# A change to a kernel

A Trainium2 kernel in raw Bass. Each change is traced through the code before it is run; then its result is given, and at the end why.

## The inputs

From the reference program:

~~~python
D_MODEL = 1024
BATCH = 1
SEQ = 1024
DEPTH = 2
GRID_W = 64
CTX_LEN = 256
HEAD_DIM = 64
GROUP_HEADS = 4
GROUP_WIDTH = GROUP_HEADS * HEAD_DIM
N_MIXERS = 4
MIX_WIDTH = N_MIXERS * GROUP_WIDTH
KV_HEADS = 2
KV_GROUPS = GROUP_HEADS // KV_HEADS
KV_WIDTH = KV_HEADS * HEAD_DIM
GDN_CONV = 3
GDN_CHUNK = 64
HGRN_CHUNK = 16
Q_BLOCK = 128
WINDOW = 128
ROPE_THETA = 10000.0
D_FF = 2816
FFN_CONV = 3
N_MOD = 6
EPS = 1e-6
NEG = -1e30
F32 = jnp.float32
IN_SIZES = (
    3 * GROUP_WIDTH,
    GROUP_WIDTH,
    2 * GROUP_HEADS,
    2 * GROUP_HEADS,
    GROUP_WIDTH,
    2 * KV_WIDTH,
    GROUP_WIDTH,
    2 * KV_WIDTH,
    GROUP_WIDTH,
    2 * GROUP_WIDTH,
    GROUP_WIDTH,
    GROUP_WIDTH,
)
IN_WIDTH = sum(IN_SIZES)
kernel_name = 'hybrid_parallel_heads_dit_block'
_drawn_inputs = setup_inputs
def setup_inputs(seed: int = 0) -> dict:
    key = jax.random.key(seed)
    ks = jax.random.split(key, 25)
    def normal(k, shape, scale):
        return jax.random.normal(k, shape, F32) * scale
    def gain(k, shape):
        return 1.0 + 0.05 * jax.random.normal(k, shape, F32)
    dt = jnp.exp(jax.random.uniform(ks[14], (DEPTH, 2, GROUP_HEADS), F32, math.log(1e-3), math.log(1e-1)))
    return {
        'x': normal(ks[0], (BATCH, SEQ, D_MODEL), 1.0),
        'c': normal(ks[1], (BATCH, D_MODEL), 1.0),
        'ctx': normal(ks[2], (BATCH, CTX_LEN, D_MODEL), 1.0),
        'c_ctx': normal(ks[3], (D_MODEL,), 1.0),
        'ada_w': normal(ks[4], (DEPTH, D_MODEL, N_MOD * D_MODEL), D_MODEL ** -0.5),
        'ada_b': normal(ks[5], (DEPTH, N_MOD * D_MODEL), 0.02),
        'norm_pre_mix': gain(ks[6], (DEPTH, D_MODEL)),
        'norm_post_mix': gain(ks[7], (DEPTH, D_MODEL)),
        'norm_pre_ffn': gain(ks[8], (DEPTH, D_MODEL)),
        'norm_post_ffn': gain(ks[9], (DEPTH, D_MODEL)),
        'w_in': normal(ks[10], (DEPTH, D_MODEL, IN_WIDTH), D_MODEL ** -0.5),
        'w_out': normal(ks[11], (DEPTH, MIX_WIDTH, D_MODEL), MIX_WIDTH ** -0.5),
        'gdn_conv_w': normal(ks[12], (DEPTH, GDN_CONV, 3 * GROUP_WIDTH), GDN_CONV ** -0.5),
        'gdn_a_log': jnp.log(jax.random.uniform(ks[13], (DEPTH, 2, GROUP_HEADS), F32, 1.0, 16.0)),
        'gdn_dt_bias': dt + jnp.log(-jnp.expm1(-dt)),
        'gdn_norm': gain(ks[15], (DEPTH, HEAD_DIM)),
        'attn_q_norm': gain(ks[16], (DEPTH, HEAD_DIM)),
        'attn_k_norm': gain(ks[17], (DEPTH, HEAD_DIM)),
        'swa_sink': normal(ks[18], (DEPTH, GROUP_HEADS), 0.5),
        'hgrn_lb_raw': normal(ks[19], (DEPTH, 2, GROUP_WIDTH), 0.5),
        'hgrn_norm': gain(ks[20], (DEPTH, HEAD_DIM)),
        'ffn_w_up': normal(ks[21], (DEPTH, D_MODEL, 2 * D_FF), D_MODEL ** -0.5),
        'ffn_conv_w': normal(ks[22], (DEPTH, FFN_CONV, 2 * D_FF), FFN_CONV ** -0.5),
        'ffn_conv_b': normal(ks[23], (DEPTH, 2 * D_FF), 0.02),
        'ffn_w_down': normal(ks[24], (DEPTH, D_FF, D_MODEL), D_FF ** -0.5),
    }
def setup_inputs(seed=0):
    import zlib
    import numpy as np
    out = dict(_drawn_inputs(seed))
    spreads = {}
    factors = {'gdn_norm': 2.953,
     'attn_q_norm': 8.0,
     'attn_k_norm': 8.0,
     'swa_sink': 59.076,
     'hgrn_lb_raw': 7.213,
     'hgrn_norm': 2.904,
     'ffn_conv_b': 4.096}
    for name, (base, spread) in spreads.items():
        noise = np.random.default_rng([zlib.crc32(name.encode()), seed]).standard_normal(out[name].shape)
        drawn = base * np.exp(spread * noise) if base else spread * noise
        out[name] = jnp.asarray(drawn.astype(out[name].dtype))
    for name, factor in factors.items():
        out[name] = (out[name] * factor).astype(out[name].dtype)
    return out
~~~

## The kernel

This version passes the check below. Parts that the changes do not touch are left out, as marked.

~~~python
from contextlib import ExitStack
import numpy as np
import concourse.bass as bass
from concourse import mybir
ALU = mybir.AluOpType
ACT = mybir.ActivationFunctionType
F32 = mybir.dt.float32
F32R = mybir.dt.float32r
U32 = mybir.dt.uint32
BF16 = mybir.dt.bfloat16
AX_X = mybir.AxisListType.X
P = 128
D_MODEL = 1024
SEQ = 1024
CTX = 256
T = SEQ + CTX
DEPTH = 2
HD = 64
H = 4
KD = D_MODEL // P
NT = T // P
# ... lines 22 to 33 left out
N_IN = 27
# ... lines 35 to 49 left out
V_SINK = V_LB + DEPTH * 4
# ... lines 51 to 103 left out
class Chip:
    def __init__(self, nc):
        self.nc = nc
        self.count = 0
# ... lines 108 to 113 left out
    def sb(self, stack, name, shape, dt=F32, side=None):
        return stack.enter_context(self.nc.sbuf_tensor(f"{name}_{self.count}", shape, dt, side=side))
    def twin(self, stack, name, shape):
        whole = self.sb(stack, name, shape)
        offset = self.nc.sbuf_base - 4 * int(np.prod(shape[1:]))
        return whole, self.nc.alloc_sbuf_tensor_at(f"{name}_rest_{self.count}", shape, F32R, offset=offset)
    def banks(self, stack, name, n):
        return stack.enter_context(self.nc.psum_tensor(f"{name}_{self.count}", [P, n * 512], F32))
    def sem(self, stack, name):
        return stack.enter_context(self.nc.semaphore(f"{name}_{self.count}"))
    def sems(self, stack, name, n):
        return [self.sem(stack, f"{name}{i}") for i in range(n)]
    def mark(self, name):
        if name not in self.lent:
            if len(self.lent) == len(self.marks):
                self.marks.append(Mark(self.sem(self.whole, f"mark{len(self.marks)}")))
            self.lent[name] = self.marks[len(self.lent)]
        return self.lent[name]
# ... lines 132 to 143 left out
        self.sem, self.base = sem, 0
    def at(self, n):
        return self.base + n
def load_phase(k, a):
    with k.phase() as st:
        own_a, vecs_dve, diff_act, own_v = (k.sem(st, s) for s in ("own_a", "vecs_dve", "diff_act", "own_v"))
        vecs_in, x_in = k.sem(st, "vecs_in"), k.sem(st, "x_in")
        with k.nc.Block() as block:
# ... lines 152 to 162 left out
            def _(act):
# ... lines 164 to 166 left out
                for l in range(DEPTH):
                    act.activation(k.all_sink[:, l], k.all_vecs[:, l, V_SINK:V_SINK + H], ACT.Copy,
                                   scale=-float(HD ** 0.5))
# ... lines 170 to 220 left out
    act.activation(out, sums, ACT.Ln, scale=1.0 / width, bias=k.eps[:, 0:1]).then_inc(own, 1)
    act.wait_ge(own, 1)
    act.sem_inc(own, -1)
    act.activation(out, out, ACT.Exp, scale=-0.5).then_inc(own, 1)
    act.wait_ge(own, 1)
    act.sem_inc(own, -1)
class Norm:
    def __init__(self, k, st, n, m_shift, m_scale, sq, acc, r, ps, spill=None, ada=None):
# ... lines 229 to 236 left out
        self.cond_done, self.ada_done, self.rows_done, self.turned = (
            k.mark(s) for s in ("ada_cond", "ada_done", "ada_rows", "ada_turned"))
# ... lines 239 to 291 left out
    def rest(self, eng, t, ready):
        k, n = self.k, self.n
        eng.tensor_tensor(k.lo[:, t, 0:n], k.h[:, t, 0:n], k.hi[:, t, 0:n].bitcast(F32), ALU.subtract)\
            .then_inc(ready, 1)
    def vector(self, dve, between):
# ... lines 297 to 333 left out
        def scale(t):
            dve.tensor_tensor(k.h[:, t, 0:n], k.xT[:, t, 0:n], self.ps[:, 0:n], ALU.mult).then_inc(self.scaled, 1)
        def rest(t):
            dve.wait_ge(self.hi_dve, 1)
            dve.sem_inc(self.hi_dve, -1)
            self.rest(dve, t, self.odd_pe)
# ... lines 340 to 394 left out
def input_projection_phase(k, a, layer):
    with k.phase() as st:
# ... lines 397 to 399 left out
        out = k.sb(st, "rows", [P, 2, T])
# ... lines 401 to 417 left out
        if layer == 0:
            early = k.h[:, :, :].rearrange("p t n -> p (t n)").rearrange("p (i c) -> p i c", c=2 * D_MODEL)
            late = ada_w[:, :, :, :].rearrange("p s n c -> p s (n c)")
            extra = k.banks(st, "ada_sums", 2)
# ... lines 422 to 659 left out
        for m, count in ((sq_done, 2), (sum_done, 2 * segments), (ln_done, 3), (root_done, 3), (gain_done, 0 if z_loaded else 2), (gated_done, 2),
                         (closed, 2)):
# ... lines 662 to 740 left out
def gdn_mixer_phase(k, qkv, bg_rows, out, with_ctx):
    with k.phase() as st:
# ... lines 743 to 753 left out
        last = [bg_rows[:, 2 * P * d:2 * P * (d + 1)].rearrange("q (r a f) -> q r a f", r=2, a=2) for d in range(2)]
# ... lines 755 to 763 left out
        after = k.sb(st, "after", [P, 2, NT, H])
# ... lines 765 to 840 left out
        with k.nc.Block() as block:
            @block.tensor
            def _(pe):
# ... lines 844 to 1069 left out
                def outputs_from_chunk(b, s, d):
# ... lines 1071 to 1079 left out
                    for a in both:
                        for p in both:
                            at = 2 * P * d + P * a + HD * r
                            mm = pe.matmul(O[half[p], at:at + HD], vn[d][half[r], p, a, :],
                                           attn[d][b % 3][half[r], 2 * a + p, :], start=False, stop=True,
                                           skip_group_check=True)
# ... lines 1086 to 1146 left out
            def _(act):
# ... lines 1148 to 1209 left out
                def key_solve(i):
# ... lines 1211 to 1215 left out
                    act.activation(wtn[:, :, :, :].rearrange("q d a t -> q (d a t)"), DT[:, :], ACT.Copy,
                                   scale=-1.0).then_inc(w_copied.sem, 1)
# ... lines 1218 to 1497 left out
def hgrn_mixer_phase(k, o, with_ctx):
    with k.phase() as st:
# ... lines 1500 to 1514 left out
        turned = [k.banks(st, f"turn{s}", 1) for s in range(2)]
        both = range(2)
        half = [slice(0, HD), slice(HD, P)]
        blocks = NT if with_ctx else SEQ // P
# ... lines 1519 to 1555 left out
        index = {e: m for m, e in enumerate(events)}
# ... lines 1557 to 1599 left out
        with k.nc.Block() as block:
# ... lines 1601 to 1615 left out
            def _(act):
                def gates(a, d):
# ... lines 1618 to 1620 left out
                    act.activation(kk[:, a, d, :], raw[:, d, :], ACT.Sigmoid, scale=-1.0).then_inc(sig_done.sem, 1)
# ... lines 1622 to 1676 left out
            def _(dve):
                def rows(a):
                    for d in both:
                        u = 2 * d + a
                        one_less = k.lb[:, 4 + u:5 + u]
                        dve.wait_ge(sig_done.sem, sig_done.at(2 * a + d + 1))
                        dve.tensor_scalar(kk[:, a, d, :], kk[:, a, d, :], one_less, None, ALU.mult)
                        dve.tensor_scalar(f[:, u, :], f[:, u, :], one_less, k.lb[:, u:u + 1], ALU.mult, ALU.add)\
                            .then_inc(rows_done.sem, 1)
# ... lines 1686 to 1799 left out
            def _(pool):
                def scale(a, l, g):
# ... lines 1802 to 1826 left out
            def _(pe):
# ... lines 1828 to 1880 left out
                def within_chunks(a, g):
# ... lines 1882 to 1885 left out
                    for c in range(c0, c0 + w):
                        for r in both:
                            for p in both:
                                at = 512 * r + HD * (c - c0)
                                mm = pe.matmul(place[half[p], at:at + HD], vt[half[r], a, c, half[p]],
                                               attn[half[r], a, p, c, :], start=(c == c0), stop=False,
                                               skip_group_check=True)
# ... lines 1893 to 1952 left out
        for m, count in ((sig_done, 4), (rows_done, 4), (clear_done, 1), (masks_done, 1), (zero_done, 1),
                         (diag_in, 4), (started, 2), (queries_scaled, 24), (diag_done, 2 * len(widths)), (diag_read, 2 * len(widths)),
                         (step_done, 24), (lv_done, 24), (dve_merged, 20), (act_merged, 4), (turn_done, 18),
                         (turn_taken, 18), (add_done, 8), (tots_done, 12), (chunk_part, 4), (gathered, 24), (out_done, 4), (out_added, 4), (wide_done, 2)):
# ... lines 1957 to 1964 left out
class DeltaQueriesAhead:
# ... lines 1966 to 1969 left out
    def load(self, eng):
        k = self.k
        for j in range(2):
            eng.dma_start(k.oT[:, j, :], k.rows[T_GDN[j]]).then_inc(k.delta_ahead[j].sem, 16)
        eng.dma_start(self.raw, k.rows[T_BETA][0:HD]).then_inc(k.gates_ahead.sem, 16)
    def rope(self, dve, n, i):
# ... lines 1976 to 1979 left out
        elif (n, i) == (2, 4):
            dve.wait_ge(k.minus_ahead.sem, k.minus_ahead.at(1))
            dve.tensor_tensor(soft, soft, lin, ALU.subtract).then_inc(k.less_ahead.sem, 1)
# ... lines 1983 to 1993 left out
    def gates(self, act, n, i):
        k = self.k
        if (n, i) == (1, 3):
            act.wait_ge(k.gates_ahead.sem, k.gates_ahead.at(16))
            act.activation(self.lin[self.used], self.raw[self.used], ACT.Copy, scale=-1.0).then_inc(k.lin_ahead.sem, 1)
# ... lines 1999 to 2002 left out
        elif (n, i) == (3, 3):
            act.wait_ge(k.less_ahead.sem, k.less_ahead.at(1))
            act.activation(self.soft[self.used], self.soft[self.used], ACT.Exp).then_inc(k.exp_ahead.sem, 1)
# ... lines 2006 to 2008 left out
        elif (n, i) == (6, 3):
            act.wait_ge(k.sum_ahead.sem, k.sum_ahead.at(1))
            act.activation(self.raw[0:2 * H], self.lin[0:2 * H], ACT.Exp, scale=-1.0).then_inc(k.beta_ahead.sem, 1)
    def close(self):
        k = self.k
        k.gates_ahead.base += 16
        k.lin_ahead.base += 2
# ... lines 2016 to 2022 stand in the diff
        self.k, self.tiles, self.x, self.swapped, self.v = k, tiles, x, swapped, v
    def load(self, eng, tail=None):
        k = self.k
        for j in range(3):
            rows = k.rows[self.tiles[j]]
            if tail is not None and j == 2:
                tail.copies(eng)
# ... lines 2030 to 2036 stand in the diff
    def rope(self, dve, n, i):
        k, j = self.k, n - 2
        if not 0 <= j < 3:
# ... lines 2040 to 2049 left out
        elif i == 8:
            dve.wait_ge(k.sin_ahead.sem, k.sin_ahead.at(j + 1))
            dve.wait_ge(k.cos_ahead.sem, k.cos_ahead.at(j + 1))
            dve.tensor_tensor(x, x, swapped, ALU.add).then_inc(k.roped_ahead.sem, 1)
# ... lines 2054 to 2062 left out
def attention_rows_phase(k, rows, normed, extra, QA, QB, KA, KB, VO):
    with k.phase() as st:
# ... lines 2065 to 2078 left out
        ready = roped if normed else k.roped_ahead
        hi_pool = k.mark("hi_pool")
        def wait_rounded(eng, e, g):
            if e:
# ... lines 2083 to 2088 stand in the diff
                if normed:
                    rows.load_values(sp)
                for g in range(2):
                    sp.wait_ge(hi_done.sem, hi_done.at(1 + g))
                    sp.dma_start(KB[own_rows[g], g, :].bitcast(F32), KA[own_rows[g], g, :].bitcast(F32)).then_inc(dup_in.sem, 16)
                for e in range(1 if normed else 2):
                    for g in range(2):
                        wait_rounded(sp, e, g)
                        sp.dma_start(QA[far_rows[g], 2 * g + e, :].bitcast(F32),
                                     QA[own_rows[g], 2 * g + e, :].bitcast(F32)).then_inc(dup_in.sem, 16)
                sp.wait_ge(dup_in.sem, dup_in.at(4 * 16 if normed else 6 * 16))
            @block.scalar
            def _(act):
# ... lines 2102 to 2106 left out
                def factor(j):
# ... lines 2108 to 2111 left out
                    act.activation(r[j], r[j], ACT.Exp, scale=-0.5).then_inc(root_done.sem, 1)
                def values():
                    act.wait_ge(vt_done.sem, vt_done.at(1))
                    for g in range(2):
                        act.activation(VO[:, g, :, 0:HD],
                                       ps[1][:, 0:T].rearrange("p (c f) -> p c f", f=P)[:, :, HD * g:HD * (g + 1)],
                                       ACT.Copy).then_inc(vo_done.sem, 1)
                def context(j):
                    act.wait_ge(sq_done.sem, sq_done.at(j + 1))
                    act.activation(x[j][:, SEQ:T], x[j][:, SEQ:T], ACT.Copy, scale=k.vec(gains[j])).then_inc(context_done.sem, 1)
# ... lines 2122 to 2132 left out
                for g in range(2):
                    act.activation(KA[own_rows[g], g, :], x[0][own_rows[g], :], ACT.Copy).then_inc(hi_done.sem, 1)
                act.wait_ge(ready.sem, ready.at(2))
                for g in range(2):
                    act.activation(QA[own_rows[g], 2 * g, :], x[1][own_rows[g], :], ACT.Copy).then_inc(hi_done.sem, 1)
                values()
            @block.vector
            def _(dve):
# ... lines 2141 to 2158 left out
                def rest_of_keys():
                    for g in range(2):
                        dve.wait_ge(hi_done.sem, hi_done.at(g + 1))
                        dve.tensor_tensor(KA[far_rows[g], g, :], x[0][own_rows[g], :],
                                          KA[own_rows[g], g, :].bitcast(F32), ALU.subtract).then_inc(lo_dve.sem, 1)
                def rest_of_queries(e):
                    for g in range(2):
                        wait_rounded(dve, e, g)
                        dve.tensor_tensor(QB[own_rows[g], 2 * g + e, :], x[1 + e][own_rows[g], :],
                                          QA[own_rows[g], 2 * g + e, :].bitcast(F32), ALU.subtract).then_inc(lo_dve.sem, 1)
# ... lines 2169 to 2191 left out
            def _(pool):
                def zero_queries(g):
                    return pool.memset(QB[far_rows[g], 2 * g:2 * g + 2, :].bitcast(F32), 0.0)
                if normed:
                    pool.memset(VO[:, :, :, HD:P], 1.0).then_inc(zero_done.sem, 1)
                    for g in range(2):
# ... lines 2198 to 2201 left out
                        pool.memset(KB[far_rows[g], g, :].bitcast(F32), 0.0).then_inc(zero_done.sem, 1)
                        pool.wait_ge(zero_done.sem, zero_done.at(4 * g + 3))
                        pool.memset(KB[one:one + 1, g, :].bitcast(F32), 1.0).then_inc(zero_done.sem, 1)
                        pool.wait_ge(zero_done.sem, zero_done.at(4 * g + 4))
# ... lines 2206 to 2211 stand in the diff
                    for g in range(2):
                        zero_queries(g).then_inc(zero_done.sem, 1)
                        pool.wait_ge(zero_done.sem, zero_done.at(g + 1))
            @block.tensor
# ... lines 2216 to 2233 left out
        rows.close()
        if normed:
            for m in (sq_done, sums_done, ln_done, root_done, context_done, roped, sin_done, cos_done, added):
                m.base += 3
        else:
            rows.close_rope()
            hi_pool.base += 2
# ... lines 2241 to 2246 stand in the diff
        self.own = [slice(HD * g, HD * (g + 1)) for g in range(2)]
        self.far = [slice(HD * (1 - g), HD * (2 - g)) for g in range(2)]
    def rounded(self, act, n, i):
        if n or i > 1:
            return
        act.activation(self.QA[self.own[i], 2 * i + 1, :], self.x[self.own[i], :], ACT.Copy).then_inc(self.k.tail_hi.sem, 1)
    def rests(self, dve, n, i):
# ... lines 2254 to 2257 left out
        dve.tensor_tensor(self.QB[self.own[g], 2 * g + 1, :], self.x[self.own[g], :],
                          self.QA[self.own[g], 2 * g + 1, :].bitcast(F32), ALU.subtract).then_inc(k.tail_lo.sem, 1)
    def copies(self, eng):
        k = self.k
        for g in range(2):
            eng.wait_ge(k.tail_hi.sem, k.tail_hi.at(g + 1))
            eng.dma_start(self.QA[self.far[g], 2 * g + 1, :].bitcast(F32), self.QA[self.own[g], 2 * g + 1, :].bitcast(F32))\
                .then_inc(k.tail_dup.sem, 16)
        eng.wait_ge(k.tail_lo.sem, k.tail_lo.at(2))
# ... lines 2267 to 2275 left out
        self.g, self.heads, self.first, self.width = g, heads, first, width
        self.units, self.maxima = units, maxima
def query_blocks(window, with_ctx):
    near_ctx = SEQ // P
    blocks = []
    for b in range(2):
        for h in (0, 2, 1, 3):
            q0 = 512 * b
            if not window:
                units = [[(j, h, q0, 512, 0, 0, ())] for j in (8, 9, 0, 1, 2, 3, 4, 5, 6, 7)]
                maxima = [(h, q0 + P * i, [(lo, n, lo) for lo, n in SEGS], (), 0, T) for i in range(4)]
            else:
                units = [[(near_ctx + j, h, q0, 512, 0, 0, ())] for j in range(2)]
                def piece(key, at):
# ... lines 2290 to 2297 left out
                for c in range(4 * b, 4 * b + 4):
                    lo, hi = max(c - 1, 0), min(c + 1, 7)
                    w = P * (hi + 1 - lo)
                    near, at_ctx, first, end = (1024, 768, 768, 1024 + w) if c % 2 and len(blocks) > 1 else (512 - w, 512, 512 - w, 768)
                    bands = (((near, 1),) if c > 0 else ()) + (((near + P * (c + 1 - lo), 2),) if c < 7 else ())
                    maxima.append((h, P * c, [(P * lo, w, near), (SEQ, CTX, at_ctx)], bands, first, end))
            blocks.append(Queries(h // 2, [h], q0, 512, units, maxima))
    if with_ctx:
        for g in range(2):
            units = [[(near_ctx + j, 2 * g + x, SEQ, CTX, CTX * x, CTX * x, ()) for x in range(2)] for j in range(2)]
            maxima = [(2 * g + x, SEQ + P * i, [(SEQ, CTX, 512 + 512 * i)], (), 512 + 512 * i, 768 + 512 * i)
# ... lines 2309 to 2321 stand in the diff
        outs = [spare[:, 512 * s:512 * s + 512] for s in range(2)]
        mrow = spare[:, 1024:1536]
# ... lines 2324 to 2329 stand in the diff
        count = len(blocks)
        first_unit = [sum(len(b.units) for b in blocks[:n]) for n in range(count + 1)]
        scale = HD ** -0.5
        far = [HD * (1 - g) for g in range(2)]
        def scores_of(n, p):
            return spare if p % 2 and n < (2 if window else 1) else scores
        def maxima_after(n, i):
            last = len(blocks[n].units) - 1
# ... lines 2338 to 2355 stand in the diff
                if tail is not None:
# ... lines 2357 to 2363 stand in the diff
                    h, q, keys, bands, lo, hi = blocks[n].maxima[p]
                    g = blocks[n].g
                    if tail is not None and (n, p) == (2, 0):
                        tail.wait(pe)
                    place = scores_of(n, p)
                    taken, shared = 4 * n + p, window and n > 1
                    if shared or n < (2 if window else 1):
# ... lines 2371 to 2384 left out
                def max_rows(n):
                    g = blocks[n].g
                    pe.wait_ge(neg_done.sem, neg_done.at(n + 1))
                    if n:
                        pe.wait_ge(mlo_done.sem, mlo_done.at(n))
                    if n and window:
                        pe.wait_ge(sink_done.sem, sink_done.at(n))
                    for p in range(4):
                        mm = pe.matmul(mrow[far[g]:far[g] + HD, p * P:(p + 1) * P],
                                       negm[:, n % 3, p:p + 1].to_broadcast([P, HD]), k.const(C_IDENT),
                                       start=True, stop=True)
                    mm.then_inc(mrow_done.sem, 1)
                def products(n, i):
                    g, u = blocks[n].g, first_unit[n] + i
# ... lines 2399 to 2404 stand in the diff
                        pe.matmul(turned[u % 2][:, at:at + w], KA[:, g, cols], QA[:, h, q:q + w],
                                  start=True, stop=False)
                        mm = pe.matmul(turned[u % 2][:, at:at + w], KB[:, g, cols], QB[:, h, q:q + w],
                                       start=False, stop=True)
                        for b_at, which in bands:
                            mm = pe.matmul(turned[u % 2][:, b_at:b_at + P], masks[:, 0, :], masks[:, which, :],
                                           start=False, stop=True, skip_group_check=True)
                    mm.then_inc(s2_done.sem, 1)
                def values(n, i):
                    g, u = blocks[n].g, first_unit[n] + i
                    if i == 0 and n >= 2:
# ... lines 2416 to 2426 stand in the diff
                    maximum(0, p)
                if window:
                    for p in range(2):
                        maximum(1, p)
# ... lines 2431 to 2449 stand in the diff
                    u = first_unit[n] + i
                    w = sum(piece[3] for piece in blocks[n].units[i])
# ... lines 2452 to 2457 stand in the diff
                    b = blocks[n]
                    o = far[b.g]
                    act.wait_ge(mrow_done.sem, mrow_done.at(n + 1))
                    place = QB[o:o + HD, b.heads[0]:b.heads[0] + len(b.heads), b.first:b.first + b.width]
                    act.activation(place, mrow[o:o + HD, 0:512].rearrange("p (a f) -> p a f", f=b.width), ACT.Copy)\
                        .then_inc(mhi_done.sem, 1)
                    if window:
                        if n >= 3:
                            act.wait_ge(den_done.sem, den_done.at(n - 2))
                        for e, h in enumerate(b.heads):
                            at = slice(e * b.width, (e + 1) * b.width)
                            ins = act.activation(sinks[HD:P, n % 3, at], mrow[o:o + HD, at], ACT.Exp,
                                                 scale=scale, bias=k.vecs[o:o + HD, V_SINK + h:V_SINK + h + 1])
                        ins.then_inc(sink_done.sem, 1)
                def inverse(n):
# ... lines 2473 to 2475 left out
                    else:
                        act.wait_ge(pv_done.sem, pv_done.at(first_unit[n + 1]))
                        if n >= 2:
                            act.wait_ge(out_done.sem, out_done.at(n - 1))
                        sums = outs[n % 2][HD:P, 0:512]
# ... lines 2481 to 2502 stand in the diff
                        if tail is not None:
                            tail.rounded(act, n, i)
                inverse(count - 1)
            @block.vector
            def _(dve):
                def maximum(n, p):
                    lo, hi = blocks[n].maxima[p][4:6]
# ... lines 2510 to 2524 left out
                def rows(n):
                    b = blocks[n]
                    o = far[b.g]
                    place = QB[o + 32:o + HD, b.heads[0]:b.heads[0] + len(b.heads), b.first:b.first + b.width]
                    dve.wait_ge(mhi_done.sem, mhi_done.at(n + 1))
                    if window:
                        dve.wait_ge(sink_done.sem, sink_done.at(n + 1))
                    dve.tensor_tensor(place, mrow[o + 32:o + HD, 0:512].rearrange("p (a f) -> p a f", f=b.width),
                                      place.bitcast(F32), ALU.subtract).then_inc(mlo_done.sem, 1)
                def denominator(n):
                    if window:
                        dve.wait_ge(pv_done.sem, pv_done.at(first_unit[n + 1]))
# ... lines 2537 to 2539 left out
                def output(n):
                    b = blocks[n]
                    dve.wait_ge(share_done.sem, share_done.at(n + 1))
                    for e, h in enumerate(b.heads):
                        at = slice(e * b.width, (e + 1) * b.width)
                        ins = dve.tensor_tensor(
# ... lines 2546 to 2551 stand in the diff
                    for p in range(2):
                        maximum(1, p)
# ... lines 2554 to 2565 stand in the diff
                            output(n - 1)
                        ahead.rope(dve, n, i)
                        if tail is not None:
                            tail.rests(dve, n, i)
                denominator(count - 1)
                output(count - 1)
                dve.wait_ge(out_done.sem, out_done.at(count))
        for m in (mrow_done, mhi_done, mlo_done, neg_done, log_done, share_done, out_done):
            m.base += count
        for m in (s1_done, max_done):
            m.base += 4 * count
        for m in (s2_done, prob_done, pv_done):
            m.base += first_unit[count]
# ... lines 2579 to 2584 stand in the diff
def load_attention_ahead(k, a, sp):
    sp.dma_start(k.table[:, :], a["consts"][:, N_MIX:NC]).then_inc(k.table_ahead.sem, 16)
    full_rows(k, None).load(sp)
def attention_groups(k, a, with_ctx):
# ... lines 2589 to 2604 stand in the diff
        k.delta = DeltaQueriesAhead(k)
        attention_phase(k, QA, QB, KA, KB, VO, 4, True, with_ctx, k.delta)
        k.table_ahead.base += 16
class Refresh:
# ... lines 2609 to 2617 left out
    def mark(self, name):
        return self.k.mark(name)
# ... lines 2620 to 2662 left out
    def exp1(self, act, s):
# ... lines 2664 to 2666 left out
        act.activation(self.r1[:, 0:w], self.r1[:, 0:w], ACT.Exp, scale=-0.5).then_inc(r1_done.sem, 1)
# ... lines 2668 to 2720 left out
    def exp2(self, act, s):
        ln2_done, r2_done = self.mark("ln2_done"), self.mark("r2_done")
        act.wait_ge(ln2_done.sem, ln2_done.at(s + 1))
        act.activation(self.factor2_of(s), self.factor2_of(s), ACT.Exp, scale=-0.5).then_inc(r2_done.sem, 1)
# ... lines 2725 to 2735 left out
    def lower(self, dve, s, t):
        hi_done, lo_done = self.mark("hi_done"), self.mark("lo_done")
        dve.wait_ge(hi_done.sem, hi_done.at(8 * s + t + 1))
        dve.scalar_tensor_tensor(self.k.lo[:, t, self.cols(s)], self.k.h[:, t, self.cols(s)],
                                 self.mod(self.m_shift, s, t), self.k.hi[:, t, self.cols(s)].bitcast(F32),
                                 ALU.add, ALU.subtract).then_inc(lo_done.sem, 1)
# ... lines 2742 to 2755 left out
def mix_out_ffn_phase(k, a, layer, n):
    with k.phase() as st:
        f = k.xT
        segs = ([(SEQ, n - SEQ)] if n > SEQ else []) + [(0, 512), (512, 512)]
        last = len(segs) - 1
# ... lines 2761 to 2777 left out
        def over(name, shape, offset, dt=F32):
# ... lines 2779 to 2859 left out
        def sync_group(sp, j, first=False, last=False):
# ... lines 2861 to 2917 left out
        def round_up(act, s):
            act.wait_ge(wu_in[s], 16)
            act.sem_inc(wu_in[s], -16)
            act.activation(wu_hi[:, s], wu_raw[:, s], ACT.Copy).then_inc(own["act"], 1)
# ... lines 2922 to 2924 left out
        def round_down(act, hi=wd_hi, raw=wd_raw):
            for u in range(FG):
                act.wait_ge(wd_in[u], 16)
                act.sem_inc(wd_in[u], -16)
                act.activation(hi[:, u], raw[:, u], ACT.Copy).then_inc(own["act"], 1)
# ... lines 2930 to 2932 left out
        def centre(act, j, u, s):
# ... lines 2934 to 2938 left out
            act.activation(k.taps[:, s, 0:4], k.vecs[:, bass.ds(V_FCONV + s * KF + j * FG + u, 4, 2 * KF)],
                           ACT.Copy).then_inc(own["act"], 1)
# ... lines 2941 to 2947 left out
        def scalar_group(act, j, parity, first=False, last=False):
            for u in range(FG):
# ... lines 2950 to 2966 left out
                act.activation(g_hi[:, parity, u, 0:n], g_whole[:, parity, u, 0:n], ACT.Copy).then_inc(own["act"], 1)
# ... lines 2968 to 2988 left out
        def vector_down(dve, first=False, last_group=False):
# ... lines 2990 to 3073 left out
        def pool_group(pool, parity, first=False, last=False):
# ... lines 3075 to 3098 left out
        with k.nc.Block() as block:
# ... lines 3100 to 3127 left out
            def _(pe):
                for i, (s, p, t) in enumerate(instances):
# ... lines 3130 to 3132 left out
                    def halves(u):
# ... lines 3134 to 3366 left out
        for m, count in ((x_closed, KD - len(by_pool)), (x_closed_pool, len(by_pool)), (fmod_done, KD), (f_done, KD), (fsq_done, KD), (facc_done, KD - 3), (fsum_done, 1), (fln_done, 1),
                         (froot_done, 1), (fscaled, KD)):
# ... lines 3369 to 3372 left out
        for m, count in ((w_hi_done, len(loads)), (w_lo_done, len(loads)), (o_hi_done, end), (o_lo_done, end),
                         (out_done, end), (evicted, end), (spilled, 16 * (last + 1))):
            m.base += count
def build(nc, a):
    k = Chip(nc)
    with ExitStack() as st:
        k.whole = st
        k.rows = nc.dram_tensor("rows", (N_IN, P, T), F32).ap()
# ... lines 3381 to 3393 left out
        k.sin_ahead, k.cos_ahead, k.roped_ahead = (Mark(k.sem(st, m)) for m in "sin_ahead cos_ahead roped_ahead".split())
# ... lines 3395 to 3406 left out
        for layer in range(DEPTH):
            with_ctx = layer < DEPTH - 1
# ... lines 3409 to 3431 left out
def layouts(x, c, ctx, c_ctx, ada_w, ada_b, norm_pre_mix, norm_post_mix, norm_pre_ffn, norm_post_ffn,
# ... lines 3433 to 3451 left out
    for l in range(DEPTH):
        w = w_in[l]
        qkv_z, beta, a, rest = w[:, :1024], w[:, 1024:1032], w[:, 1032:1040], w[:, 1040:].copy()
        for at in (0, 512):
            q = rest[:, at:at + 256].reshape(-1, H, HD)[:, heads]
            rest[:, at:at + 256] = q.reshape(-1, 256)
        last = np.zeros((D_MODEL, P), w.dtype)
# ... lines 3459 to 3496 left out
~~~

## The check

Each version is built for the chip and then run in the instruction-level simulator with its race detector on. The run must end, and the outputs must be finite and agree with the reference within bounds. A version can fail by a data race, a semaphore race, a deadlock, NaN or inf, wrong values, a read of memory that it has not written, or a refusal by the build. The simulator fills memory that was never written with NaN and refuses most reads of bytes that still belong to an earlier tile.

## Change 1, to the kernel above

~~~diff
--- before.py
+++ after.py
@@ -2016,7 +2016,7 @@
         for m in (k.minus_ahead, k.less_ahead, k.plus_ahead, k.exp_ahead, k.log_ahead, k.sum_ahead, k.decay_ahead,
                   k.beta_ahead):
             m.base += 1
-    def load_values(self, eng):
+    def load_values(self, eng, behind_rope=False):
         pass
 class RowsAhead:
     def __init__(self, k, tiles, x, swapped, v):
@@ -2030,7 +2030,9 @@
             eng.dma_start(self.x[j], rows).then_inc(k.x_ahead[j].sem, 16)
             for e in range(2):
                 eng.dma_start(self.swapped[j][e:P:2, 0:SEQ], rows[1 - e:P:2, 0:SEQ]).then_inc(k.swapped_ahead[j].sem, 16)
-    def load_values(self, eng):
+    def load_values(self, eng, behind_rope=False):
+        if behind_rope:
+            eng.wait_ge(self.k.roped_ahead.sem, self.k.roped_ahead.at(1))
         eng.dma_start(self.v, self.k.rows[self.tiles[3]]).then_inc(self.k.v_ahead.sem, 16)
     def gates(self, act, n, i):
         pass
@@ -2083,6 +2085,7 @@
                 eng.wait_ge(hi_pool.sem, hi_pool.at(1 + g))
             else:
                 eng.wait_ge(hi_done.sem, hi_done.at(3 + 2 * e + g))
+        ones_done = k.mark("ones_done")
         with k.nc.Block() as block:
             @block.sync
             def _(sp):
@@ -2206,6 +2209,8 @@
                         pool.memset(KB[one + 32:one + 33, g, :].bitcast(F32), 1.0).then_inc(zero_done.sem, 1)
                     pool.wait_ge(zero_done.sem, zero_done.at(9))
                 else:
+                    pool.memset(VO[:, :, :, HD:P], 1.0).then_inc(ones_done.sem, 1)
+                    pool.wait_ge(ones_done.sem, ones_done.at(1))
                     pool.wait_ge(k.roped_ahead.sem, k.roped_ahead.at(3))
                     for g in range(2):
                         pool.tensor_copy(QA[own_rows[g], 2 * g + 1, :], x[2][own_rows[g], :]).then_inc(hi_pool.sem, 1)
@@ -2241,6 +2246,7 @@
         for m, n in ((vt_done, 1), (vo_done, 2), (hi_done, 4), (lo_dve, 4 if normed else 6),
                      (dup_in, 64 if normed else 96), (zero_done, 9 if normed else 2)):
             m.base += n
+        ones_done.base += 0 if normed else 1
 class LastQueries:
     def __init__(self, k, x, QA, QB):
         self.k, self.x, self.QA, self.QB = k, x, QA, QB
@@ -2309,13 +2315,18 @@
                       for x in range(2) for i in range(2)]
             blocks.append(Queries(g, [2 * g, 2 * g + 1], SEQ, CTX, units, maxima))
     return blocks
-def attention_phase(k, QA, QB, KA, KB, VO, oT_tile, window, with_ctx, ahead=None, tail=None):
+def attention_phase(k, QA, QB, KA, KB, VO, oT_tile, window, with_ctx, ahead=None, tail=None, halves=None):
     with k.phase() as st:
         masks = k.sb(st, "masks", [P, 3, P], F32R)
-        prob = k.sb(st, "prob", [P, 3, 512])
+        prob, prob_lo = k.twin(st, "prob", [P, 3, 512])
         negm = k.sb(st, "negm", [P, 3, 4])
         share = k.sb(st, "share", [HD, 2, 512])
-        sinks = k.sb(st, "sinks", [P, 3, 512])
+        if window:
+            sinks = k.sb(st, "sinks", [P, 3, 512])
+        else:
+            prob_hi = k.sb(st, "prob_hi", [P, 3, 512], F32R)
+            VO_hi, value_rests = halves
+        ahead_by = 1 if window else 2
         scores = k.banks(st, "scores", 3)
         turned = [k.banks(st, f"turned{s}", 1) for s in range(2)]
         spare = k.banks(st, "outs", 3)
@@ -2324,6 +2335,8 @@
         names = ("masks_in s1_done max_done neg_done mrow_done mhi_done mlo_done sink_done s2_done prob_done "
                  "pv_done den_done share_done out_done").split()
         log_done = k.mark("log_done")
+        prob_hi_done, prob_lo_done, value_hi_done, value_lo_done, value_rounded = (
+            k.mark(m) for m in "prob_hi_done prob_lo_done value_hi_done value_lo_done value_rounded".split())
         masks_in, s1_done, max_done, neg_done, mrow_done, mhi_done, mlo_done, sink_done, s2_done, prob_done, \
             pv_done, den_done, share_done, out_done = (k.mark(n) for n in names)
         blocks = query_blocks(window, with_ctx)
@@ -2338,18 +2351,21 @@
             if window:
                 here = [(n + 2, p) for p in range(4) if min(p, last) == i] if n + 2 < count else []
             elif n + 1 < 8:
-                here = [(n + 1, i // 2)] if i % 2 == 0 and (2 if n == 0 else 0) <= i < 8 else []
+                here = [(n + 1, (0, 2, 4, 5).index(i))] if i in (0, 2, 4, 5) and (n or i) else []
             elif n == 7 and with_ctx:
                 here = [(8, i)] if i < 4 else [(9, i - 5)] if 5 <= i < 9 else []
             else:
                 here = []
             return here
         def rows_after(n, i):
-            if n + 1 >= count:
-                return False
             if window:
-                return i == min(1, len(blocks[n].units) - 2)
-            return i == (7 if n < 7 else 4 if n == 7 else 0)
+                return [n + 1] if n + 1 < count and i == min(1, len(blocks[n].units) - 2) else []
+            if n < 7:
+                return [n + 1] if i == 6 else []
+            return [{4: 8, 9: 9}[i]] if with_ctx and n == 7 and i in (4, 9) else []
+        def unit_after(n, i):
+            u = first_unit[n] + i + ahead_by
+            return next(((m, u - first_unit[m]) for m in range(count) if first_unit[m] <= u < first_unit[m + 1]), None)
         with k.nc.Block() as block:
             @block.sync
             def _(sp):
@@ -2357,7 +2373,7 @@
                     ahead.load(sp, tail)
                 else:
                     ahead.load(sp)
-                ahead.load_values(sp)
+                ahead.load_values(sp, not window)
             @block.tensor
             def _(pe):
                 def maximum(n, p):
@@ -2399,6 +2415,8 @@
                     if i == 0:
                         pe.wait_ge(mlo_done.sem, mlo_done.at(n + 1))
                     if u >= 2:
+                        if not window:
+                            pe.wait_ge(prob_hi_done.sem, prob_hi_done.at(u - 1))
                         pe.wait_ge(prob_done.sem, prob_done.at(u - 1))
                     for key, h, q, w, at, out, bands in blocks[n].units[i]:
                         cols = slice(key * P, (key + 1) * P)
@@ -2416,11 +2434,26 @@
                         pe.wait_ge(out_done.sem, out_done.at(n - 1))
                     if window and u == 0:
                         pe.wait_ge(max_done.sem, max_done.at(8))
-                    pe.wait_ge(prob_done.sem, prob_done.at(u + 1))
+                    if window:
+                        pe.wait_ge(prob_done.sem, prob_done.at(u + 1))
+                    else:
+                        pe.wait_ge(prob_hi_done.sem, prob_hi_done.at(u + 1))
+                        pe.wait_ge(prob_lo_done.sem, prob_lo_done.at(u + 1))
+                        if u == 0:
+                            pe.wait_ge(value_rounded.sem, value_rounded.at(2))
+                            pe.wait_ge(value_lo_done.sem, value_lo_done.at(2))
                     for e, (key, h, q, w, at, out, bands) in enumerate(blocks[n].units[i]):
-                        mm = pe.matmul(outs[n % 2][:, out:out + w], VO[:, g, key, :], prob[:, u % 3, at:at + w],
-                                       start=(i == 0 and e == 0), stop=(i == len(blocks[n].units) - 1),
-                                       skip_group_check=True)
+                        first, last = i == 0 and e == 0, i == len(blocks[n].units) - 1
+                        if window:
+                            mm = pe.matmul(outs[n % 2][:, out:out + w], VO[:, g, key, :], prob[:, u % 3, at:at + w],
+                                           start=first, stop=last, skip_group_check=True)
+                        else:
+                            pe.matmul(outs[n % 2][:, out:out + w], VO_hi[:, g, key, :], prob_hi[:, u % 3, at:at + w],
+                                      start=first, stop=False, skip_group_check=True)
+                            pe.matmul(outs[n % 2][0:HD, out:out + w], value_rests[:, g, key, :], prob_hi[:, u % 3, at:at + w],
+                                      start=False, stop=False, skip_group_check=True)
+                            mm = pe.matmul(outs[n % 2][:, out:out + w], VO_hi[:, g, key, :], prob_lo[:, u % 3, at:at + w],
+                                           start=False, stop=last, skip_group_check=True)
                     mm.then_inc(pv_done.sem, 1)
                 pe.wait_ge(masks_in.sem, masks_in.at(1))
                 for p in range(4):
@@ -2431,19 +2464,17 @@
                 max_rows(0)
                 for p in range(2, 4) if window else range(1):
                     maximum(1, p)
-                products(0, 0)
+                for i in range(ahead_by):
+                    products(0, i)
                 for n in range(count):
-                    last = len(blocks[n].units) - 1
-                    for i in range(last + 1):
-                        if i < last:
-                            products(n, i + 1)
-                        elif n + 1 < count:
-                            products(n + 1, 0)
+                    for i in range(len(blocks[n].units)):
+                        if unit_after(n, i):
+                            products(*unit_after(n, i))
                         values(n, i)
                         for m, p in maxima_after(n, i):
                             maximum(m, p)
-                        if rows_after(n, i):
-                            max_rows(n + 1)
+                        for m in rows_after(n, i):
+                            max_rows(m)
             @block.scalar
             def _(act):
                 def exponential(n, i):
@@ -2452,6 +2483,9 @@
                     act.wait_ge(s2_done.sem, s2_done.at(u + 1))
                     if u >= 3:
                         act.wait_ge(pv_done.sem, pv_done.at(u - 2))
+                    if not window:
+                        act.activation(prob_hi[:, u % 3, 0:w], turned[u % 2][:, 0:w], ACT.Exp, scale=scale)\
+                            .then_inc(prob_hi_done.sem, 1)
                     act.activation(prob[:, u % 3, 0:w], turned[u % 2][:, 0:w], ACT.Exp, scale=scale)\
                         .then_inc(prob_done.sem, 1)
                 def rows(n):
@@ -2481,22 +2515,27 @@
                     act.activation(share[:, n % 2, :], sums, ACT.Ln).then_inc(log_done.sem, 1)
                     act.wait_ge(log_done.sem, log_done.at(n + 1))
                     act.activation(share[:, n % 2, :], share[:, n % 2, :], ACT.Exp, scale=-1.0).then_inc(share_done.sem, 1)
+                if not window:
+                    for g in range(2):
+                        act.activation(value_rests[:, g, :, :], VO[:, g, :, 0:HD], ACT.Copy)\
+                            .then_inc(value_hi_done.sem, 1)
+                    for g in range(2):
+                        act.wait_ge(value_lo_done.sem, value_lo_done.at(g + 1))
+                        act.activation(VO_hi[:, g, :, :], VO[:, g, :, :], ACT.Copy).then_inc(value_rounded.sem, 1)
                 act.activation(masks[:, 0, :], k.const(C_IDENT), ACT.Copy)
                 act.activation(masks[:, 1:3, :],
                                k.table[:, 0:3 * P].rearrange("p (m f) -> p m f", f=P)[:, 0:3:2, :], ACT.Copy)\
                     .then_inc(masks_in.sem, 1)
                 act.preload_act_table_set("natural_log_exp_and_others")
                 rows(0)
-                exponential(0, 0)
+                for i in range(ahead_by):
+                    exponential(0, i)
                 for n in range(count):
-                    last = len(blocks[n].units) - 1
-                    for i in range(last + 1):
-                        if i < last:
-                            exponential(n, i + 1)
-                        elif n + 1 < count:
-                            exponential(n + 1, 0)
-                        if rows_after(n, i):
-                            rows(n + 1)
+                    for i in range(len(blocks[n].units)):
+                        if unit_after(n, i):
+                            exponential(*unit_after(n, i))
+                        for m in rows_after(n, i):
+                            rows(m)
                         if n and i == 0:
                             inverse(n - 1)
                         ahead.gates(act, n, i)
@@ -2546,6 +2585,18 @@
                             k.oT[HD * (h % 2):HD * (h % 2 + 1), oT_tile + b.g, b.first:b.first + b.width],
                             outs[n % 2][0:HD, at], share[:, n % 2, at], ALU.mult)
                     ins.then_inc(out_done.sem, 1)
+                def rest(n, i):
+                    u = first_unit[n] + i
+                    w = sum(piece[3] for piece in blocks[n].units[i])
+                    dve.wait_ge(prob_hi_done.sem, prob_hi_done.at(u + 1))
+                    dve.wait_ge(prob_done.sem, prob_done.at(u + 1))
+                    dve.tensor_tensor(prob_lo[:, u % 3, 0:w], prob[:, u % 3, 0:w], prob_hi[:, u % 3, 0:w].bitcast(F32),
+                                      ALU.subtract).then_inc(prob_lo_done.sem, 1)
+                if not window:
+                    for g in range(2):
+                        dve.wait_ge(value_hi_done.sem, value_hi_done.at(g + 1))
+                        dve.tensor_tensor(value_rests[:, g, :, :], VO[:, g, :, 0:HD],
+                                          value_rests[:, g, :, :].bitcast(F32), ALU.subtract).then_inc(value_lo_done.sem, 1)
                 for p in range(4):
                     maximum(0, p)
                 if window:
@@ -2554,12 +2605,17 @@
                 rows(0)
                 for p in range(2, 4) if window else range(1):
                     maximum(1, p)
+                if not window:
+                    rest(0, 0)
                 for n in range(count):
                     for i in range(len(blocks[n].units)):
+                        u = first_unit[n] + i + 1
+                        if not window and u < first_unit[count]:
+                            rest(*((n, i + 1) if u < first_unit[n + 1] else (n + 1, 0)))
                         for m, p in maxima_after(n, i):
                             maximum(m, p)
-                        if rows_after(n, i):
-                            rows(n + 1)
+                        for m in rows_after(n, i):
+                            rows(m)
                         if n and i == 0:
                             denominator(n - 1)
                         if n and i == 1:
@@ -2579,6 +2635,11 @@
         if window:
             for m in (sink_done, den_done):
                 m.base += count
+        else:
+            for m in (prob_hi_done, prob_lo_done):
+                m.base += first_unit[count]
+            for m in (value_hi_done, value_lo_done, value_rounded):
+                m.base += 2
         masks_in.base += 1
 def full_rows(k, v):
     return RowsAhead(k, (T_BK, T_BQ, T_BQ + 1, T_BV), [k.oT[:, t, :] for t in (0, 1, 4)], [k.oT[:, t, :] for t in (2, 3, 5)], v)
@@ -2589,16 +2650,18 @@
     with k.phase() as st:
         QA, QB = (k.sb(st, n, [P, H, T], F32R) for n in ("QA", "QB"))
         KA, KB = (k.sb(st, n, [P, 2, T], F32R) for n in ("KA", "KB"))
-        VO = k.sb(st, "VO", [P, 2, NT, P])
+        VO, VO_hi = k.twin(st, "VO", [P, 2, NT, P])
         assert k.nc.sbuf_base == k.table_at
         k.sb(st, "trig_place", [P, NC - N_MIX])
         extra = k.sb(st, "extra", [P, 3, T])
         full = full_rows(k, extra[:, 0, :])
         window = RowsAhead(k, (T_CK, T_CQ, T_CQ + 1, T_CV), [k.oT[:, t, :] for t in (0, 1, 4)],
-                           [k.oT[:, 5, :], extra[:, 0, :], extra[:, 1, :]], extra[:, 2, :])
+                           [k.oT[:, 5, :], extra[:, 0, :], extra[:, 1, :]], k.oT[:, 5, :])
+        rests_at = k.nc.sbuf_base - 4 * T
+        value_rests = k.nc.alloc_sbuf_tensor_at(f"value_rests_{k.count}", [P, 2, NT, HD], F32R, offset=rests_at)
         attention_rows_phase(k, full, True, extra, QA, QB, KA, KB, VO)
         tail = LastQueries(k, full.x[2], QA, QB)
-        attention_phase(k, QA, QB, KA, KB, VO, 2, False, with_ctx, window, tail)
+        attention_phase(k, QA, QB, KA, KB, VO, 2, False, with_ctx, window, tail, (VO_hi, value_rests))
         tail.close()
         attention_rows_phase(k, window, False, extra, QA, QB, KA, KB, VO)
         k.decay_place = extra
~~~

### Trace

1. Hunks in order.
- Both `load_values` gain `behind_rope`; `RowsAhead` then waits `roped_ahead.at(1)` before the value DMA.
- Rows phase: mark `ones_done`; the non-normed pool branch memsets `VO[:, :, :, HD:P]` to 1.0; base += 1.
- `attention_phase`: `prob`/`prob_lo` twin, `prob_hi` replaces `sinks` when not window, `halves`, `ahead_by`, five new marks.
- `maxima_after` and `rows_after` re-timed; `unit_after` added.
- SP passes `not window`.
- PE `products` waits `prob_hi_done`; `values` issues three F32R matmuls into `outs[n % 2]`; loops run `ahead_by` ahead.
- ACT: second Exp into `prob_hi`; prologue writes `value_rests`, `VO_hi`.
- DVE: `rest` writes `prob_lo`; prologue subtracts into `value_rests`.
- Bases advance.
- `attention_groups`: `VO`/`VO_hi` twin; window values go to `k.oT[:, 5, :]`; `value_rests` placed at `sbuf_base - 4 * T`.

2. Space and aliases. The twins add nothing, and `prob_hi` (6144 bytes) replaces `sinks`. `value_rests` is 2·10·64·4 = 5120 bytes = 4·T, exactly `extra[:, 2, :]`, where the window values used to land. The new writes carry no wait against the preceding rows phase; the close of a phase is left out. Six marks are added; the semaphore total cannot be formed.

3. Value split. ACT writes `value_rests[g]` (`value_hi_done` g+1). DVE waits for that, writes VO minus it in place (`value_lo_done` g+1). ACT waits `value_lo_done.at(g + 1)` before rounding `VO[g]` in place as `VO_hi[g]`; its own earlier read of `VO[g]` is covered through the same chain. PE at u=0 waits `value_rounded.at(2)` and `value_lo_done.at(2)`. No cycle: both prologues precede every other wait. The ones columns are rewritten as 1.0 under `VO_hi`, and rewritten under `VO` by the new pool memset, whose engine waits `ones_done.at(1)`.

4. Window values into `oT[:, 5]`. That tile holds `swapped[0]`. `roped_ahead` reaches 1 at `rope` with j=0 (n=2, i=8), the add that reads `swapped` last. SP waits for it before the DMA. To reach (2, 8), DVE needs of this phase's DMAs only those of `ahead.load`, which SP issued earlier. The window output into tiles 4 and 5 comes one phase after the values are consumed.

5. PE order, non-window, ten units per block: max(0,0..3), max_rows(0), max(1,0), products u0, u1; then per trip products(u+2), values(u), maxima, max_rows. Block 0: i=2,4,5 give max(1,1..3), i=6 gives max_rows(1). Block 1: i=0,2,4,5 give all four of block 2. Block 7 with context: max(8,·) at i=0..3, rows 8 at i=4, max(9,·) at i=5..8, rows 9 at i=9. Products(8,0) (u=80) come at trip (7,8), products(9,0) (u=82) at trip (8,0), both after their rows. Last trips u=82,83 have no `unit_after`. The waits inside `maximum` are left out.

6. Deadlock? Trip u: products(u+2) waits `prob_done.at(u+1)`, exp(u), which needs s2 of u and `pv_done.at(u-2)`; both are earlier on PE. values(u) needs rest(u), issued by DVE at the start of trip u-1, ahead of that trip's maxima. ACT trip (n,6): exp(n,8) needs products(n,8) and values(n,5), then rows(n+1) needs max_rows(n+1), which follows values(n,6). DVE trip (n,6): rest(n,7), then rows(n+1). PE trip (n,8) waits `mlo_done.at(n+2)`, already reachable. ACT trip (n,0): exp(n,2), then inverse(n-1) needs values(n-1,9), done earlier. Trip (7,9): max_rows(9) waits `mlo_done.at(9)`, from DVE trip (7,4). No cycle appears.

7. Slots. `turned[u % 2]` is overwritten by products(u) after both exps of u-2. `prob_hi[u % 3]` and `prob[u % 3]` are overwritten by exp(u) after `pv_done.at(u-2)`, values(u-3), which itself waited rest(u-3); DVE's reads are covered. rest(u) waits both exp semaphores and writes `prob_lo` in place. The two exps read one bank from the same engine.

8. New neighbours in `mrow`. Is ACT `rows(n)` apart from DVE `rows(n)`? DVE waits `mhi_done.at(n + 1)`. max_rows(n) waits `mlo_done.at(n)`. These are unchanged and hold under the new positions. `negm[n % 3]`: block 9 uses slot 0, last read by max_rows(6), which precedes PE's max(9,·) that feeds the write.

9. Accumulation in `outs`. First matmul `start=first` over 128 partitions clears the bank; the second adds on partitions 0..63, the third on all. For context blocks e=1 writes columns 256..511 with `start=False`, bits clear, so it overwrites; per the Trainium skill, "PSUM — Partial Sum Buffer", that idiom holds for disjoint columns. The shape `value_rests[:, g, key, :]` is [128, 64] against output `[0:HD]`. That page mentions float32r forcing col_grp without refusing such an output. The passing code's printed F32R matmuls all write 128 partitions, so a 64-column F32R stationary is new; the Trainium skill does not say it is refused.

10. Values. VO_hi·hi + rest·hi + VO_hi·lo equals VO·prob less lo·rest, a second-order term; the denominator rows get hi+lo. `VO_hi` and the first `value_rests` come from the same ACT Copy rounding, so hi+rest reproduces VO.

11. Names over shared bytes. Who writes under each name before the read? `prob_lo`: DVE rest, before PE. `prob`: ACT rewrites it after `prob_lo` held those bytes. `VO_hi`: whole, by ACT. `VO` in the window phase: `values()` writes columns 0:HD for all ten chunks, pool the rest. `value_rests`: whole, by ACT. `extra[:, 2]` afterwards: the window rows no longer load there, and `k.decay_place = extra` follows; the views `raw`, `lin`, `soft` and the window rows phase's use of `extra` are left out. The printed uses write `raw` by DMA and `lin` by ACT before reading.

12. The window path with `ahead_by = 1` issues the same sequence as before: `unit_after` gives (n,i+1) or (n+1,0). `DeltaQueriesAhead.load_values` ignores its flag. Counts: `prob_hi_done`, `prob_lo_done` rise once per unit, the value marks twice, matching the base updates.

13. Weighing. No printed line gives a certain fault. The open risks are the 64-column F32R matmul, the semaphore total, and left-out reads of `extra[:, 2]`. The riskiest new access is the value DMA into `k.oT[:, 5, :]`, closed by `eng.wait_ge(self.k.roped_ahead.sem, self.k.roped_ahead.at(1))`. The forecast is a pass.

Verdict before the run: it passes the check (chance of passing: 62 in 100).

### Result

The version passed the check.

## Why change 1 passed

A near version read memory that it had not written, or went out of bounds:

~~~text
RuntimeError: Attempt to read data for sbuf tensor VO_7 (id: 73) accessed memory that's potentially conflicting with
  - VO_rest_7_3631 (line 119, 
~~~

From that version to this one:

~~~diff
--- before.py
+++ after.py
@@ -2086,4 +2086,5 @@
             else:
                 eng.wait_ge(hi_done.sem, hi_done.at(3 + 2 * e + g))
+        ones_done = k.mark("ones_done")
         with k.nc.Block() as block:
             @block.sync
@@ -2209,4 +2210,6 @@
                     pool.wait_ge(zero_done.sem, zero_done.at(9))
                 else:
+                    pool.memset(VO[:, :, :, HD:P], 1.0).then_inc(ones_done.sem, 1)
+                    pool.wait_ge(ones_done.sem, ones_done.at(1))
                     pool.wait_ge(k.roped_ahead.sem, k.roped_ahead.at(3))
                     for g in range(2):
@@ -2244,4 +2247,5 @@
                      (dup_in, 64 if normed else 96), (zero_done, 9 if normed else 2)):
             m.base += n
+        ones_done.base += 0 if normed else 1
 class LastQueries:
     def __init__(self, k, x, QA, QB):
~~~

The weakest place is the ones half of `VO`. The twin puts `VO_hi` (tensor `VO_rest`) over the bytes of `VO`, and the new prologue `act.activation(VO_hi[:, g, :, :], VO[:, g, :, :], ACT.Copy)` rewrites all 128 columns under the second name. The window phase reads the old name again in `pe.matmul(outs[n % 2][:, out:out + w], VO[:, g, key, :], ...)`. Before it, `values()` rewrites only `VO[:, g, :, 0:HD]`. In the passing kernel before the change, the `normed` memset protected columns 64 to 127 for both phases, because no second name wrote those bytes.

The deciding rule comes from the check and the message: most reads, a matmul's among them, are refused where the bytes were last written under another tensor. The near version lacks the second memset, and its message names that pair, `VO_7` against `VO_rest_7_3631`. It does not name the instruction; the window value matmul is the likely reader.

`pool.memset(VO[:, :, :, HD:P], 1.0).then_inc(ones_done.sem, 1)` in the non-normed branch puts those columns back under `VO`. Pool waits `ones_done.at(1)` within the rows phase, and `ones_done.base += 0 if normed else 1` keeps the mark's base equal to its semaphore's count for the mark's next use. On a chip the near version's bytes would likely still hold 1.0, copied in place (not run).

The trace in hindsight. Step 11 decided it: asking who writes under each name, it found "`values()` writes columns 0:HD for all ten chunks, pool the rest"; step 3 named the same memset. Step 13 ranked the DMA into `k.oT[:, 5, :]` riskiest, while the near version broke at the ones columns. Steps 2, 4, 5, 8 and 11 rested on left-out lines: the phase close, the earlier steps of `rope`, the waits in `maximum`, the `negm` write, the users of `extra`. Step 9 called the 64-column F32R stationary new, which the printed code does not establish, since the dtypes of the 64-partition matmuls in the two mixer phases are left out. The result settles, for the build and simulator alone, the 64-column F32R matmul, the semaphore total and the reads of `extra[:, 2]`.

To carry over. When a change adds a second tensor name over a buffer and writes the whole buffer through it, list every later read under the old name and check that each byte range, including constants set once earlier, is written again under that name first.
